# A change to a kernel

A Trainium2 kernel in Tile. Each change is traced through the code before it is run; then its result is given, and at the end why.

## The inputs

From the reference program:

~~~python
D_MODEL = 2048
BATCH = 1
SEQ = 256
DEPTH = 2
DEC_BATCH = 8
DEC_SEQ = 4
PAST_LEN = 2048
PAGE_SIZE = 128
N_MIXERS = 2
N_CONV_LAYERS = (DEPTH + 1) // 2
N_SSM_LAYERS = DEPTH // 2
N_META = 16
D_CONV = D_MODEL
CONV_WIDTH = 3
SSM_GROUP_WIDTH = 16
SSM_GROUPS = D_MODEL // SSM_GROUP_WIDTH
SSM_STATE = 64
D_FF = 4 * D_MODEL
NORM_EPS = 1e-6
kernel_name = "hybrid_shortconv_s5_decoder_step"
~~~

The reference program's inputs, by name, type and shape:

~~~text
x_prompt: float32 [1, 256, 2048]
x_sample: float32 [8, 4, 2048]
state_conv: float32 [1, 8, 2, 2048]
state_ssm_re: float32 [1, 8, 128, 64]
state_ssm_im: float32 [1, 8, 128, 64]
meta_tokens: float32 [16, 2048]
norm_mixer: float32 [2, 2048]
norm_mlp: float32 [2, 2048]
norm_final: float32 [2048]
conv_w_in: float32 [1, 2048, 6144]
conv_w: float32 [1, 3, 2048]
conv_w_out: float32 [1, 2048, 2048]
ssm_lambda_re: float32 [1, 128, 64]
ssm_lambda_im: float32 [1, 128, 64]
ssm_log_step: float32 [1, 128]
ssm_b_re: float32 [1, 128, 64, 16]
ssm_b_im: float32 [1, 128, 64, 16]
ssm_c_re: float32 [1, 128, 16, 64]
ssm_c_im: float32 [1, 128, 16, 64]
ssm_d: float32 [1, 2048]
ssm_glu_w_a: float32 [1, 2048, 2048]
ssm_glu_w_b: float32 [1, 2048, 2048]
mlp_w_up: float32 [2, 2048, 8192]
mlp_w_down: float32 [2, 8192, 2048]
~~~

## The kernel

This version passes the check below. Parts that the changes do not touch are left out, as marked.

~~~python
import math
from contextlib import ExitStack
import concourse.bass as bass
import concourse.tile as tile
from concourse import mybir
from concourse.masks import make_identity
F32 = mybir.dt.float32
F32R = mybir.dt.float32r
I32 = mybir.dt.int32
AF = mybir.ActivationFunctionType
ALU = mybir.AluOpType
PSUM = bass.MemoryType.PSUM
DRAM = bass.MemoryType.DRAM
P = 128
D = 2048
DFF = 8192
NT = D // P
NK = 76
NP = 68
NS = 8
NM = 4
NL = NK - NM
N0 = 4 * NK
N1 = 4 * NL
EPS = 1e-6
LOOK = 2
NRAW = 4
BGOFF = 14
ULAG = 2
WP = 15
EARLY = [(("b", 0), 2), (("a", 0), 2), (("b", 1), 2), (("a", 1), 4), (("b", 2), 6), (("a", 2), 8), (("b", 3), 12)]
LATE = EARLY + [(("a", 3), 0)]
PERSTEP = ((0, 0), (0, 0), (0, 1), (1, 1), (1, 1), (1, 1), (0, 1), (1, 1), (1, 1), (1, 1), (1, 1), (1, 0), (0, 1),
           (1, 1), (1, 1), (1, 0))
class WeightStream:
    def __init__(self, nc, pool, slots):
        self.nc, self.pool, self.slots = nc, pool, slots
        self.raw, self.split = {}, {}
        self.idx = 0
        self.ndma = 0
        self.nprep = 0
        self.limit = len(slots)
    def dma_to(self, n):
        while self.ndma < min(n, self.limit):
            r = self.pool.tile([P, 2, 512], F32, tag="raw", name="raw", bufs=NRAW)
            self.nc.sync.dma_start(out=r, in_=self.slots[self.ndma][0])
            self.raw[self.ndma] = r
            self.ndma += 1
    def prep_to(self, n):
        while self.nprep < min(n, self.limit):
            i = self.nprep
            self.dma_to(i + 1)
            r = self.raw.pop(i)
            hi = self.pool.tile([P, 2, 512], F32R, tag="whi", name="whi", bufs=3)
            lo = self.pool.tile([P, 2, 512], F32R, tag="wlo", name="wlo", bufs=3)
            self.nc.scalar.activation(out=hi, in_=r, func=AF.Copy)
            eng = self.nc.gpsimd if self.slots[i][1] == "pool" else self.nc.vector
            eng.tensor_tensor(out=lo, in0=r, in1=hi.bitcast(F32), op=ALU.subtract)
            self.split[i] = (hi, lo)
            self.nprep += 1
    def take(self):
        i = self.idx
        self.prep_to(i + LOOK + 1)
        self.dma_to(i + LOOK + 1 + NRAW)
        self.idx += 1
        return self.split.pop(i)
def build(ctx, tc, I, O, dbg=None):
    nc = tc.nc
    V, S, G, T = nc.vector, nc.scalar, nc.gpsimd, nc.tensor
    cp = ctx.enter_context(tc.tile_pool(name="cp", bufs=1))
    wp = ctx.enter_context(tc.tile_pool(name="wp", bufs=1))
    rp = ctx.enter_context(tc.tile_pool(name="rp", bufs=1))
    tp = ctx.enter_context(tc.tile_pool(name="tp", bufs=2))
    pp = ctx.enter_context(tc.tile_pool(name="pp", bufs=1, space=PSUM))
    dp = ctx.enter_context(tc.tile_pool(name="dp", bufs=1, space=DRAM))
    ctx.enter_context(tc.manual_schedule())
    banks = pp.tile([P, 4096], F32, name="banks")
    turn = [0]
    def psum():
        turn[0] += 1
        i = (turn[0] - 1) % 7
        return banks[:, i * 512:(i + 1) * 512]
    def psum1():
        return banks[:, 3584:4096]
    slots = []
    def wslot(w, k0, c0, eng="dve"):
        slots.append((w[k0 * P:(k0 + 2) * P, c0:c0 + 512].rearrange("(t p) c -> p t c", p=P), eng))
    def wgroup(w, kts, c0, eng="dve"):
        for k0 in range(kts[0], kts[-1] + 1, 2):
            wslot(w, k0, c0, eng)
    KALL = list(range(NT))
    def wmlp(l):
        up, down = I["mlp_w_up"][l], I["mlp_w_down"][l]
        for f in range(9):
            if f < 8:
                for mg in range(2):
                    wgroup(up, KALL, f * 1024 + mg * 512)
            if f > 0:
                for mg in range(4):
                    wgroup(down, list(range((f - 1) * 8, f * 8)), mg * 512)
    w_in = I["conv_w_in"][0]
    for mg in range(4):
        for off in (D, 2 * D, 0):
            wgroup(w_in, KALL, off + mg * 512)
    for mg in range(4):
        wgroup(I["conv_w_out"][0], KALL, mg * 512)
    wmlp(0)
    gname = {"a": "ssm_glu_w_a", "b": "ssm_glu_w_b"}
    for (n, mg), c in EARLY:
        wgroup(I[gname[n]][0], KALL[:c], mg * 512)
    for (n, mg), c in LATE:
        wgroup(I[gname[n]][0], KALL[c:], mg * 512)
    wmlp(1)
    W = WeightStream(nc, wp, slots)
    tasks = []
    bg = []
    heavy = [True]
    def later(fn, delay=1, front=False):
        if front:
            i = 0
            while i < len(tasks) and tasks[i][2]:
                i += 1
            tasks.insert(i, (W.idx + delay, fn, True))
        else:
            tasks.append((W.idx + delay, fn, False))
    pend = []
    def run_pend():
        p = pend[:]
        pend.clear()
        for f in reversed(p):
            f()
    def pop_tasks(n):
        run_pend()
        if tasks and tasks[0][2] and tasks[0][0] <= W.idx:
            tasks.pop(0)[1]()
            if heavy[0]:
                return
        k = 0
        i = 0
        while i < len(tasks) and k < n:
            if not tasks[i][2] and tasks[i][0] <= W.idx:
                tasks.pop(i)[1]()
                k += 1
            else:
                i += 1
    def flush():
        while tasks or pend:
            run_pend()
            if tasks:
                tasks.pop(0)[1]()
    def slot_order(si, last):
        if last:
            return [(m, kk) for m in range(4) for kk in range(2)]
        order = [(m, kk) for kk in range(2) for m in range(4 if si else 3)]
        if si == 0:
            order += [(3, 0), (3, 1)]
        return order
    def products(ps, kts, rhs, n):
        def mm(m, kk, si, hi, lo):
            xh, xl = rhs(kts[si + kk])
            o = ps[m][:, :n]
            wh, wl = hi[:, kk, m * P:(m + 1) * P], lo[:, kk, m * P:(m + 1) * P]
            T.matmul(out=o, lhsT=wh, rhs=xh, start=si == 0 and kk == 0, stop=False)
            T.matmul(out=o, lhsT=wh, rhs=xl, start=False, stop=False)
            T.matmul(out=o, lhsT=wl, rhs=xh, start=False, stop=si + 2 >= len(kts) and kk == 1)
        return mm
    def group(kts, rhs, n, rate=1, fast=False):
        ps = [psum() for _ in range(4)]
        mm = products(ps, kts, rhs, n)
        for si in range(0, len(kts), 2):
            while si == 0 and len(tasks) > 3 and tasks[3][2]:
                tasks.pop(0)[1]()
            run_pend()
            hi, lo = W.take()
            order = slot_order(si, si + 2 >= len(kts))
            for m, kk in order[:4]:
                mm(m, kk, si, hi, lo)
            pop_tasks(rate)
            for m, kk in order[4:]:
                mm(m, kk, si, hi, lo)
            if len(tasks) > 5 or fast:
                pop_tasks(rate)
            else:
                run_pend()
            if bg:
                f = bg[0]
                if hasattr(f, "__next__"):
                    if next(f, bg) is bg:
                        bg.pop(0)
                else:
                    bg.pop(0)
                    if f is not None:
                        it = f()
                        if hasattr(it, "__next__") and next(it, bg) is not bg:
                            bg.insert(0, it)
        return ps
    ident = cp.tile([P, P], F32, name="ident")
    ones = cp.tile([P, P], F32, name="ones")
    pv = cp.tile([P, P], F32, name="pv")
    a4 = cp.tile([P, 5, 64], F32, name="a4")
    h = cp.tile([P, NT, N0], F32, name="h")
    acc = cp.tile([P, N0], F32, name="acc")
    rstd = cp.tile([P, N0], F32, name="rstd")
    rstd2 = cp.tile([P, N0], F32, name="rstd2")
    one1 = cp.tile([P, 1], F32, name="one1")
    MIX, MLP, FIN, CONV = 0, 32, 64, 80
    def pcol(base, t):
        return pv[:, base + t:base + t + 1]
    V.memset(one1, 1.0)
    V.memset(ones, 1.0)
    make_identity(nc, ident)
    G.memset(acc, 0.0)
    def warm_pe(n):
        ps = psum1()
        for _ in range(n):
            T.matmul(out=ps[:, :P], lhsT=ones, rhs=ones, start=True, stop=True)
    warm_pe(4)
    wc = tp.tile([P, 1], F32, tag="warm", name="wc")
    S.activation(out=wc, in_=one1, func=AF.Sqrt)
    xin = rp.tile([P, 2 * 8 * N0], F32, tag="HID", name="xin", bufs=2)
    xin2 = rp.tile([P, 2 * 8 * N0], F32, tag="HID", name="xin2", bufs=2)
    xc = [xin[:, 0:4096].rearrange("p (j c) -> p j c", j=4), xin2[:, 0:4096].rearrange("p (j c) -> p j c", j=4)]
    big = rp.tile([P, 12000], F32, tag="BIG", name="big")
    vyr = rp.tile([P, 2304], F32, tag="VYR", name="vyr")
    past = big[:, 6400:6656].rearrange("p (t r) -> p t r", t=NT)
    ncv = big[:, 6656:6944].rearrange("p (t r) -> p t r", t=NT)
    meta = I["meta_tokens"].rearrange("(k j) d -> k j d", j=4)
    xpr = I["x_prompt"][0].rearrange("(k j) d -> k j d", j=4)
# ... lines 229 to 231 left out
    def load_xp(c, n):
        nc.sync.dma_start(out=xc[c // 1024][NM:NP, :, c % 1024:c % 1024 + n], in_=xpr[:, :, c:c + n])
# ... lines 234 to 256 left out
    def cols(ap, n):
        v = ap.rearrange("p (j k) -> p j k", j=4)
        return v[:, :, v.shape[2] - n // 4:]
    def square_acc(t, n, eng=None, first=None, tag="sq", late=False):
# ... lines 261 to 264 left out
        if eng is None:
            sq = tp.tile([P, N0], F32, tag=tag, name="sq")
# ... lines 267 to 269 left out
        def add():
            (eng if eng is not None and t < 10 else V).tensor_tensor(out=acc[:, :n], in0=acc[:, :n], in1=sq[:, :n], op=ALU.add)
        if late:
            pend.append(lambda: pend.append(add))
        elif eng is None:
            pend.append(add)
        else:
            add()
    def scale_hi(x, t, n, base):
        S.activation(out=cols(x[:, 0, t, :n], n), in_=cols(h[:, t, :], n), func=AF.Copy, scale=pcol(base, t))
    def scale_lo(x, t, n, base):
        V.scalar_tensor_tensor(out=cols(x[:, 1, t, :n], n), in0=cols(h[:, t, :], n), scalar=pcol(base, t),
                               in1=cols(x[:, 0, t, :n], n).bitcast(F32), op0=ALU.mult, op1=ALU.subtract)
    def norm_tile(x, t, n, base, eng=None):
        square_acc(t, n, eng)
        scale_hi(x, t, n, base)
        pend.append(lambda: scale_lo(x, t, n, base))
    def rsqrt_from(ps, s, y, out, then=None):
        V.tensor_scalar(out=s, in0=ps, scalar1=1.0 / D, scalar2=EPS, op0=ALU.mult, op1=ALU.add)
        S.activation(out=out, in_=s, func=AF.Sqrt)
        def rest():
            V.reciprocal(out=y, in_=out)
            V.tensor_tensor(out=out, in0=y, in1=y, op=ALU.mult)
            V.scalar_tensor_tensor(out=out, in0=out, scalar=-0.5, in1=s, op0=ALU.mult, op1=ALU.mult)
            V.scalar_tensor_tensor(out=out, in0=out, scalar=1.5, in1=y, op0=ALU.add, op1=ALU.mult)
            if then is not None:
                then()
        pend.append(rest)
    def make_rstd(n, then=None):
        ps = psum1()
        T.matmul(out=ps[:, :n], lhsT=ones, rhs=acc[:, :n], start=True, stop=True)
        s = tp.tile([P, N0], F32, tag="sq", name="ns")
        y = tp.tile([P, N0], F32, tag="sq", name="ny")
        rsqrt_from(ps[:, :n], s[:, :n], y[:, :n], rstd[:, :n], then)
    xs = rp.tile([P, 2, NT, N0], F32R, tag="XS", name="xs")
    def params():
        ps = psum1()
        T.transpose(out=ps[:, :32], in_=prow[:32], identity=ident[:32, :32])
        V.tensor_copy(out=pv[:, :32], in_=ps[:, :32])
    def params2():
        ps = psum1()
        T.transpose(out=ps[:, :96], in_=prow2[:96], identity=ident[:96, :96])
        pend.append(lambda: V.tensor_copy(out=pv[:, 32:], in_=ps[:, :96]))
    def load_x(t, ps):
        for j in range(4):
            T.transpose(out=ps[:, j * NK:(j + 1) * NK],
                        in_=xc[t // 8][:NK, j, (t % 8) * P:(t % 8 + 1) * P], identity=ident[:NK, :NK])
        return ps
    def load_cp(t, ps):
        V.tensor_copy(out=h[:, t, :], in_=ps[:, :N0])
        scale_hi(xs, t, N0, MIX)
    def load_tile(t):
        ps = load_x(t, psum1())
        def cp():
            load_cp(t, ps)
            pend.append(lambda: scale_lo(xs, t, N0, MIX))
        pend.append(cp)
    p8 = [load_x(0, psum())]
    params()
    load_cp(0, p8[0])
    for t in range(1, 4):
        p8.append(load_x(t, psum()))
        load_cp(t, p8[t])
        if t == 1:
# ... lines 334 to 337 left out
    for t in range(4, 8):
        p8.append(load_x(t, psum()))
    W.prep_to(3)
    load_cp(4, p8[4])
    def lo_of(*ts):
        pend.append(lambda: [scale_lo(xs, t, N0, MIX) for t in ts])
    def squares(t, n):
        for u in range(t, t + n):
            square_acc(u, N0, G, False)
# ... lines 347 to 352 left out
    def load_past():
        ps = psum1()
        for t in range(NT):
            T.transpose(out=ps[:, t * 16:(t + 1) * 16], in_=scv[:, t * P:(t + 1) * P], identity=ident[:16, :16])
        pend.append(lambda: V.tensor_copy(out=past, in_=ps[:, :256].rearrange("p (t r) -> p t r", t=NT)))
    def rstd_conv():
        make_rstd(N0, lambda: V.tensor_tensor(out=rstd2, in0=rstd, in1=rstd, op=ALU.mult))
    d_b = dp.tile([2, 64, P, 16], F32, name="d_b")
    d_c = dp.tile([2, 64, P, 80], F32, name="d_c")
    d_m1 = dp.tile([NT, 2, 64, 4, 2, 64], F32, name="d_m1")
    d_m2 = dp.tile([NT, 2, 64, 4, 2, 64], F32, name="d_m2")
    d_u = dp.tile([D, N0], F32, name="d_u")
    d_rot = dp.tile([NT, P, 12 * NP], F32, name="d_rot")
    d_t = dp.tile([4, 16, P, 16, 4], F32, name="d_t")
    def prep_tasks():
        L = []
# ... lines 369 to 371 left out
        MAGIC = 12582912.0
        TWO_PI_A, TWO_PI_B = 6.28125, 1.9340515136718750e-3
        TWO_PI_C = 2 * math.pi - TWO_PI_A - TWO_PI_B
        EXPC = [1.0 / math.factorial(k) for k in range(9)]
        def nat(i, n=64):
            return st["vy"][:, i * 64:i * 64 + n]
        def t_alloc():
            st["vy"] = rp.tile([P, 2304], F32, tag="VYR", name="nat")
            st["big"] = rp.tile([P, 12000], F32, tag="BIG", name="prep")
            bg_ = st["big"]
            G.dma_start(out=nat(0), in_=I["ssm_lambda_re"][0])
            G.dma_start(out=nat(1), in_=I["ssm_lambda_im"][0])
            G.dma_start(out=nat(2, 1), in_=I["ssm_log_step"].rearrange("o g -> g o"))
            G.dma_start(out=nat(30, 16), in_=I["ssm_d"][0].rearrange("(g c) -> g c", c=16))
            G.dma_start(out=nat(31, 16), in_=I["norm_mixer"][1].rearrange("(g c) -> g c", c=16))
            G.dma_start(out=bg_[:, 0:1024], in_=I["ssm_b_re"][0].rearrange("g p c -> g (p c)"))
            G.dma_start(out=bg_[:, 1024:2048], in_=I["ssm_b_im"][0].rearrange("g p c -> g (p c)"))
        L.append(t_alloc)
        L += [None] * 3
        def vexp(x, out, ta, tb, tcc):
# ... lines 392 to 405 left out
        def t_exp():
            yield from vexp(nat(2, 1), nat(3, 1), nat(4, 1), nat(5, 1), nat(6, 1))
            yield
            V.tensor_scalar(out=nat(7), in0=nat(0), scalar1=nat(3, 1), scalar2=None, op0=ALU.mult)
            yield from vexp(nat(7), nat(24), nat(4), nat(5), nat(6))
# ... lines 411 to 425 left out
        def cmul(o, a, b):
            t = nat(4)
            V.tensor_tensor(out=nat(o), in0=nat(a), in1=nat(b), op=ALU.mult)
            V.tensor_tensor(out=t, in0=nat(a + 1), in1=nat(b + 1), op=ALU.mult)
            V.tensor_tensor(out=nat(o), in0=nat(o), in1=t, op=ALU.subtract)
            V.tensor_tensor(out=nat(o + 1), in0=nat(a), in1=nat(b + 1), op=ALU.mult)
            V.tensor_tensor(out=t, in0=nat(a + 1), in1=nat(b), op=ALU.mult)
            V.tensor_tensor(out=nat(o + 1), in0=nat(o + 1), in1=t, op=ALU.add)
# ... lines 434 to 453 left out
        def t_wnorm():
            for o, n in ((st["big"][:, 0:1024], 64), (st["big"][:, 1024:2048], 64), (nat(30, 16), 1)):
                v = o.rearrange("g (p c) -> g p c", c=16)
                V.tensor_tensor(out=v, in0=v, in1=nat(31, 16).unsqueeze(1).to_broadcast([P, n, 16]), op=ALU.mult)
                if n > 1:
                    yield
        def t_pow():
            for o, a, b in ((10, 8, 8), (12, 10, 8), (14, 10, 10), (18, 16, 8), (20, 18, 8), (22, 20, 8)):
                cmul(o, a, b)
                if o != 22:
                    yield
        def t_a4():
            ps = psum1()
            for ri in range(2):
                T.transpose(out=ps[:64, ri * P:(ri + 1) * P], in_=nat(14 + ri), identity=ident)
            V.memset(nat(28, P), 0.0)
            for x in range(4):
                T.matmul(out=ps[32 * x:32 * x + 16, 256:256 + P], lhsT=nat(30, 16), rhs=ident, start=True, stop=True)
            yield
            for x in range(4):
                sl = slice(32 * x, 32 * x + 16)
                V.tensor_copy(out=nat(28, 32)[sl].rearrange("r (c s) -> r c s", s=4),
                              in_=ps[sl, 256:256 + P].rearrange("r (c x s) -> r c x s", x=4, s=4)[:, :, x, :])
                V.tensor_copy(out=nat(29, 16)[sl], in_=ident[sl, sl])
            yield
            for g2 in range(2):
                sl = slice(g2 * 64, g2 * 64 + 64)
                re = ps[:64, 0:P].rearrange("p (q g) -> p q g", g=2)[:, :, g2]
                im = ps[:64, P:2 * P].rearrange("p (q g) -> p q g", g=2)[:, :, g2]
                V.tensor_copy(out=a4[sl, 0, :], in_=re)
                V.tensor_copy(out=a4[sl, 1, :], in_=im)
        def t_unit():
            def unit(o, c, s_):
                V.tensor_tensor(out=nat(5), in0=nat(c), in1=nat(c), op=ALU.mult)
                V.tensor_tensor(out=nat(6), in0=nat(s_), in1=nat(s_), op=ALU.mult)
                V.tensor_tensor(out=nat(5), in0=nat(5), in1=nat(6), op=ALU.add)
                V.tensor_scalar(out=nat(5), in0=nat(5), scalar1=-0.5, scalar2=1.5, op0=ALU.mult, op1=ALU.add)
                V.tensor_tensor(out=nat(o), in0=nat(c), in1=nat(5), op=ALU.mult)
                V.tensor_tensor(out=nat(o + 1), in0=nat(s_), in1=nat(5), op=ALU.mult)
            unit(0, 26, 25)
            yield
            cmul(2, 0, 0)
            yield
            cmul(0, 2, 2)
            yield
            unit(0, 0, 1)
            V.tensor_tensor(out=nat(27), in0=nat(24), in1=nat(24), op=ALU.mult)
            V.tensor_tensor(out=nat(27), in0=nat(27), in1=nat(27), op=ALU.mult)
        def t_a4b():
            ps = psum1()
            for x, n in enumerate((27, 0, 1)):
                T.transpose(out=ps[:64, x * P:(x + 1) * P], in_=nat(n), identity=ident)
            yield
            for g2 in range(2):
                sl = slice(g2 * 64, g2 * 64 + 64)
                V.tensor_copy(out=a4[sl, 2:5, :],
                              in_=ps[:64, 0:3 * P].rearrange("p (x q g) -> p x q g", x=3, g=2)[:, :, :, g2])
        L += [t_exp, t_trig, t_abar]
        L.extend([t_wnorm, t_pow, None, t_a4, t_unit, t_a4b])
        def t_w(ri, tau):
            bg_ = st["big"]
            b = [bg_[:, x * 1024:(x + 1) * 1024].rearrange("g (p c) -> g p c", c=16) for x in range(2)]
            tmp = bg_[:, 2048:3072].rearrange("g (p c) -> g p c", c=16)
            wb = bg_[:, 3072:7168].rearrange("g (p t c) -> g p t c", t=4, c=16)
            e = [nat(16 + 2 * tau + x).unsqueeze(2).to_broadcast([P, 64, 16]) for x in range(2)]
            o = wb[:, :, tau, :]
            V.tensor_tensor(out=o, in0=b[ri], in1=e[0], op=ALU.mult)
            yield
            V.tensor_tensor(out=tmp, in0=b[1 - ri], in1=e[1], op=ALU.mult)
            yield
            V.tensor_tensor(out=o, in0=o, in1=tmp, op=ALU.subtract if ri == 0 else ALU.add)
        def t_wm(ri, tau):
            bg_ = st["big"]
            wb = bg_[:, 3072:7168].rearrange("g (p t c) -> g p t c", t=4, c=16)
            mb = bg_[:, 7168:11264].rearrange("g (j c p) -> g j c p", j=4, c=16)
            S.activation(out=mb[:, 3 - tau], in_=wb[:, :, tau, :].rearrange("g p c -> g c p"), func=AF.Copy)
        def t_wout(ri):
            bg_ = st["big"]
            G.dma_start(out=d_b[ri].rearrange("p g c -> g p c"),
                        in_=bg_[:, 3072:7168].rearrange("g (p t c) -> g p t c", t=4, c=16)[:, :, 0, :])
        def t_m1out(ri, a):
            for g in (2 * a, 2 * a + 1):
                G.dma_start(out=d_m1[:, g % 2, :, g // 2, ri, :],
                            in_=st["big"][g::8, 7168:11264].rearrange("t (x p) -> t x p", p=64))
        for ri in range(2):
            for tau in range(4):
                L.append(lambda ri=ri, tau=tau: t_w(ri, tau))
            L += [None]
            for tau in range(4):
                L.append(lambda ri=ri, tau=tau: t_wm(ri, tau))
            L += [None, lambda ri=ri: t_wout(ri)]
            L += [lambda ri=ri, a=a: t_m1out(ri, a) for a in range(4)]
            L += [None] * 6
        def t_cload():
            bg_ = st["big"] = rp.tile([P, 12000], F32, tag="BIG", name="prep2")
            G.dma_start(out=bg_[:, 0:1024], in_=I["ssm_c_re"][0].rearrange("g c p -> g (c p)"))
            G.dma_start(out=bg_[:, 1024:2048], in_=I["ssm_c_im"][0].rearrange("g c p -> g (c p)"))
        def t_cneg():
            bg_ = st["big"]
            S.activation(out=bg_[:, 1024:2048], in_=bg_[:, 1024:2048], func=AF.Copy, scale=-1.0)
        L.extend([t_cload, None, None, None, t_cneg])
        def cbuf(ri, hf):
            off = 4096 + ((ri * 2 + hf) % 2) * 2560
            return st["big"][:, off:off + 2560].rearrange("g (p x) -> g p x", p=32)
        def t_m2(ri, hf, i):
            bg_ = st["big"]
            ps_ = slice(hf * 32, hf * 32 + 32)
            c = [bg_[:, x * 1024:(x + 1) * 1024].rearrange("g (c p) -> g p c", c=16)[:, ps_, :] for x in range(2)]
            if i == 0:
                o = cbuf(ri, hf)[:, :, 0:16]
                S.activation(out=o, in_=c[ri], func=AF.Copy)
                return
            o = cbuf(ri, hf)[:, :, 16:80].rearrange("g p (c i) -> g p c i", i=4)[:, :, :, i - 1]
            tmp = bg_[:, 2048:2560].rearrange("g (p c) -> g p c", c=16)
            a = [nat(8 + 2 * (i - 1) + x)[:, ps_].unsqueeze(2).to_broadcast([P, 32, 16]) for x in range(2)]
            V.tensor_tensor(out=o, in0=c[ri], in1=a[0], op=ALU.mult)
            yield
            V.tensor_tensor(out=tmp, in0=c[1 - ri], in1=a[1], op=ALU.mult)
            yield
            V.tensor_tensor(out=o, in0=o, in1=tmp, op=ALU.add if ri == 0 else ALU.subtract)
        def t_m2out(ri, hf, a):
            cb = cbuf(ri, hf)
            ps_ = slice(hf * 32, hf * 32 + 32)
            if a == 0:
                G.dma_start(out=d_c[ri].rearrange("p g x -> g p x")[:, ps_, :], in_=cb)
            for g in (2 * a, 2 * a + 1):
                G.dma_start(out=d_m2[:, g % 2, ps_, g // 2, ri, :],
                            in_=cb[g::8, :, 16:80])
        for ri in range(2):
            for hf in range(2):
                for i in range(5):
                    L.append(lambda ri=ri, hf=hf, i=i: t_m2(ri, hf, i))
                    L += [None] * (i == 0)
                for a in range(4):
                    L.append(lambda ri=ri, hf=hf, a=a: t_m2out(ri, hf, a))
        L += [None] * 4
        def t_kalloc():
            st["big"] = rp.tile([P, 12000], F32, tag="BIG", name="prep3")
        def kld(c):
            off = (c % 2) * 1536
            b = st["big"]
            return (b[:, off:off + 256].rearrange("r (g c) -> r g c", g=16),
                    b[:, off + 256:off + 1536].rearrange("r (g x) -> r g x", g=16))
        def t_kload(c):
            wl, cl = kld(c)
            gs = slice(c * 16, c * 16 + 16)
            G.dma_start(out=wl, in_=d_b.rearrange("r p g c -> (r p) g c")[:, gs, :])
            G.dma_start(out=cl, in_=d_c.rearrange("r p g x -> (r p) g x")[:, gs, :])
        def toep(j):
            return st["big"][:, 3072 + j * 2048:5120 + j * 2048].rearrange("r (g e i) -> r g e i", e=16, i=4)
        def t_kmm(c):
            wl, cl = kld(c)
            wf = st["big"][:, (c % 2) * 1536:(c % 2) * 1536 + 272]
            ps = psum1()
            for s_ in range(4):
                for x in range(4):
                    g = x * 4 + s_
                    T.matmul(out=ps[32 * x:32 * x + 32, s_ * 80:(s_ + 1) * 80], lhsT=wf[:, g * 16:g * 16 + 32],
                             rhs=cl[:, g, :], start=True, stop=True)
            def ev():
                v = ps[:, :320].rearrange("r (s x) -> r s x", s=4)
                S.activation(out=toep(0)[:, c * 4:c * 4 + 4, :, 0], in_=v[:, :, 0:16], func=AF.Copy)
                S.activation(out=toep(0)[:, c * 4:c * 4 + 4, :, 1:4],
                             in_=v[:, :, 16:80].rearrange("r s (e i) -> r s e i", i=4)[:, :, :, 0:3], func=AF.Copy)
            pend.append(ev)
        def t_d():
            tmp = st["big"][:, 0:512].rearrange("r (g e) -> r g e", e=16)
            G.tensor_tensor(out=tmp, in0=nat(29, 16).unsqueeze(1).to_broadcast([P, 32, 16]),
                            in1=nat(28, 32).unsqueeze(2).to_broadcast([P, 32, 16]), op=ALU.mult)
            G.tensor_tensor(out=toep(0)[:, :, :, 0], in0=toep(0)[:, :, :, 0], in1=tmp, op=ALU.add)
            G.memset(st["big"][:, 5120:11264], 0.0)
        def t_shift(j):
            S.activation(out=toep(j)[:, :, :, j:4], in_=toep(0)[:, :, :, 0:4 - j], func=AF.Copy)
        def t_tout(j):
            dst = d_t[j].rearrange("c (k x s) e i -> c x k (s e i)", x=4, s=4)
            for x in range(4):
                G.dma_start(out=dst[:, x],
                            in_=toep(j)[32 * x:32 * x + 16].rearrange("r (k s) e i -> r k (s e i)", s=4))
        def rot_buf(u):
            return st["big"][:, 6656 + (u % 2) * 1632:6656 + (u % 2 + 1) * 1632]
        def t_rot(u):
            e = rot_buf(u).rearrange("p (q x k) -> p q x k", x=3, k=NP)
            t1, t2 = (st["big"][:, 9920 + i * 512:10432 + i * 512].rearrange("p (q x k) -> p q x k", q=8, x=2)
                      for i in range(2))
            G.memset(e[:, :, 0, 0:1], 1.0)
            G.memset(e[:, :, 1, 0:1], 0.0)
            V.tensor_copy(out=e[:, :, 0:2, 1], in_=a4[:, 3:5, u * 8:u * 8 + 8].rearrange("p x q -> p q x"))
            for n in (1, 2, 4, 8, 16, 32, 64):
                m = min(n, NP - 1 - n)
                src = e[:, :, 0:2, 1:1 + m]
                cn, sn = (e[:, :, x, n:n + 1].unsqueeze(2).to_broadcast([P, 8, 2, m]) for x in range(2))
                a, b = t1[:, :, :, :m], t2[:, :, :, :m]
                V.tensor_tensor(out=a, in0=src, in1=cn, op=ALU.mult)
                V.tensor_tensor(out=b, in0=src[:, :, ::-1], in1=sn, op=ALU.mult)
                if n == 32:
                    yield
                V.tensor_tensor(out=e[:, :, 0, n + 1:n + 1 + m], in0=a[:, :, 0], in1=b[:, :, 0], op=ALU.subtract)
                V.tensor_tensor(out=e[:, :, 1, n + 1:n + 1 + m], in0=a[:, :, 1], in1=b[:, :, 1], op=ALU.add)
                if n in (4, 8, 16):
                    yield
            S.activation(out=e[:, :, 2, :], in_=e[:, :, 1, :], func=AF.Copy, scale=-1.0)
        def t_rotout(u):
            G.dma_start(out=d_rot[2 * u:2 * u + 2].rearrange("t p x -> p t x"),
                        in_=rot_buf(u).rearrange("p (t x) -> p t x", t=2))
        L.append(t_kalloc)
        L += [lambda: t_kload(0), lambda: t_kload(1)]
        L += [None] * 12
        for c in range(8):
            L.append(lambda c=c: t_kmm(c))
            if c < 6:
                L.append(lambda c=c: t_kload(c + 2))
            L += [lambda c=c: t_rot(c), lambda c=c: t_rotout(c)]
        L += [t_d, lambda: t_tout(0)]
        for j in range(1, 4):
            L += [lambda j=j: t_shift(j), lambda j=j: t_tout(j)]
        return L
    ct = [big[:, i * 304:(i + 1) * 304] for i in range(4)]
    vx = [big[:, 1216 + i * 456:1216 + (i + 1) * 456].rearrange("p (b k) -> p b k", b=6) for i in range(4)]
    z = [None, None]
    def rhs_of(x):
        return lambda kt: (x[:, 0, kt, :], x[:, 1, kt, :])
    def rhs_hid(b):
        return lambda kt: (b[kt // 8][:, 0, kt % 8, :], b[kt // 8][:, 1, kt % 8, :])
    def split(src, dh, dl):
        S.activation(out=dh, in_=src, func=AF.Copy)
        pend.append(lambda: V.tensor_tensor(out=dl, in0=src, in1=dh.bitcast(F32), op=ALU.subtract))
    def ev_c(t, i, ps):
        if t < 4:
            S.activation(out=ct[i], in_=ps[:, :N0], func=AF.Copy)
        else:
            V.tensor_tensor(out=ct[i], in0=ps[:, :N0], in1=rstd2, op=ALU.mult)
    def ev_h(t, i, ps):
        v = vx[i]
        vn = v[:, 2:6, :].rearrange("p b k -> p (b k)")
        V.tensor_tensor(out=vn, in0=ps[:, :N0], in1=ct[i], op=ALU.mult)
        if t < 4:
            V.tensor_tensor(out=vn, in0=vn, in1=rstd2, op=ALU.mult)
        G.tensor_copy(out=v[:, 0:2, 1:NP], in_=v[:, 4:6, 0:NP - 1])
        G.memset(v[:, 0:2, 0:1], 0.0)
        G.tensor_copy(out=v[:, 0:2, NP:NK], in_=past[:, t, :].rearrange("p (b s) -> p b s", b=2))
        G.tensor_copy(out=ncv[:, t, :].rearrange("p (b k) -> p b k", b=2), in_=v[:, 4:6, NP - 1:NK])
    def taps(t, i):
        v = vx[i].rearrange("p b k -> p (b k)")
        c = ct[i]
        S.activation(out=c, in_=v[:, 0:N0], func=AF.Copy, scale=pcol(CONV, t))
        def rest():
            for w in (1, 2):
                V.scalar_tensor_tensor(out=c, in0=v[:, w * NK:w * NK + N0], scalar=pcol(CONV + 16 * w, t), in1=c,
                                       op0=ALU.mult, op1=ALU.add)
            V.tensor_tensor(out=c, in0=c, in1=rstd, op=ALU.mult)
        pend.append(rest)
    def ev_b(t, i, ps):
        c1 = tp.tile([P, N0], F32, tag="ea", name="c1")
        V.tensor_tensor(out=c1, in0=ps[:, :N0], in1=ct[i], op=ALU.mult)
        zt = z[t // 8]
        split(c1, zt[:, 0, t % 8, :], zt[:, 1, t % 8, :])
    for mg in range(4):
        for part in range(3):
            if mg == 0 and part == 0:
                later(rstd_conv, 7)
            ps = group(KALL, rhs_of(xs), N0, fast=mg == 0 and part == 0)
            if mg % 2 == 0 and part == 2:
                z[mg // 2] = rp.tile([P, 2, 8, N0], F32R, tag="HID", name="z", bufs=2)
            for i in range(4):
                t = mg * 4 + i
                if part == 0:
                    later(lambda t=t, i=i, p=ps[i]: ev_c(t, i, p), front=True)
                    if mg == 0 and i == 3:
                        later(params2)
                        later(load_past)
                elif part == 1:
                    later(lambda t=t, i=i, p=ps[i]: ev_h(t, i, p), front=True)
                    later(lambda t=t, i=i: taps(t, i), 2 + i)
                else:
                    later(lambda t=t, i=i, p=ps[i]: ev_b(t, i, p), front=True)
    def h_add(t, ps, n):
        hv = cols(h[:, t, :], n)
        V.tensor_tensor(out=hv, in0=hv, in1=cols(ps[:, :n], n), op=ALU.add)
    cvt = [None]
    def conv_state_out(c):
        if c == 0:
            cvt[0] = rp.tile([P, 2304], F32, tag="VYR", name="cvt")
        cv = cvt[0]
        ps = psum1()
        for t in range(4):
            T.transpose(out=ps[:18, t * P:(t + 1) * P], in_=ncv[:, c * 4 + t, :], identity=ident)
        def ev():
            S.activation(out=cv[:18, c * 512:(c + 1) * 512], in_=ps[:18, :512], func=AF.Copy)
            if c == 3:
                for b in range(2):
                    G.dma_start(out=O[2][0, 0, b:b + 1, :], in_=cv[b * 9:b * 9 + 1, :D])
                    G.dma_start(out=O[5][0, :, b, :], in_=cv[b * 9 + 1:b * 9 + 9, :D])
        pend.append(ev)
    xs_mlp = rp.tile([P, 2, NT, N0], F32R, tag="XS", name="xs_m0")
    def ev_out(x, t, ps, n, base):
        h_add(t, ps, n)
        norm_tile(x, t, n, base)
    bg += [None] * BGOFF + prep_tasks()
    for mg in range(4):
        ps = group(KALL, rhs_hid(z), N0)
        for i in range(4):
            later(lambda t=mg * 4 + i, p=ps[i]: ev_out(xs_mlp, t, p, N0, MLP), front=True)
        if mg == 0:
            for c in range(4):
                later(lambda c=c: conv_state_out(c))
    if dbg and dbg.get("stage") == 1:
        flush()
        nc.sync.dma_start(out=dbg["h"], in_=h)
        return
    def ev_up(hb, i, ps, n):
        zt = tp.tile([P, N0], F32, tag="ea", name="zt")
        V.tensor_tensor(out=zt[:, :n], in0=ps[:, :n], in1=rstd[:, :n], op=ALU.mult)
        at = tp.tile([P, N0], F32, tag="eb", name="at")
        V.scalar_tensor_tensor(out=at[:, :n], in0=zt[:, :n], scalar=0.0, in1=zt[:, :n], op0=ALU.max, op1=ALU.mult)
        split(at[:, :n], hb[:, 0, i, :n], hb[:, 1, i, :n])
    def mlp(x, n, base, last_ev):
        later(lambda: make_rstd(n), 5)
        hb = [None] * 8
        for f in range(9):
            if f < 8:
                hb[f] = rp.tile([P, 2, 8, N0], F32R, tag="HID", name="hid", bufs=2)
                for mg in range(2):
                    ps = group(KALL, lambda kt: (x()[:, 0, kt, :n], x()[:, 1, kt, :n]), n)
                    for i in range(4):
                        later(lambda b=hb[f], k=mg * 4 + i, p=ps[i]: ev_up(b, k, p, n), front=True)
            if f > 0:
                b = hb[f - 1]
                for mg in range(4):
                    ps = group(range(8), lambda kt: (b[:, 0, kt, :n], b[:, 1, kt, :n]), n)
                    for i in range(4):
                        t = mg * 4 + i
                        later(lambda t=t, p=ps[i]: h_add(t, p, n), front=True)
                        if f == 8 and mg == 3:
                            last_ev(t)
                    if f == 8 and mg < 3:
                        for i in range(4):
                            last_ev(mg * 4 + i)
    ssm = {}
    gh = [None, None]
    def ssm_alloc():
        xr = ssm["xr"] = rp.tile([P, 2 * NT * N0], F32, tag="XS", name="ssm_xr")
        vy = rp.tile([P, 2304], F32, tag="VYR", name="vy")
        b = ssm["big"] = rp.tile([P, 12000], F32, tag="BIG", name="ssm_big")
        ssm["m1"] = [xr[:, i * 512:(i + 1) * 512].rearrange("p (n m) -> p n m", m=64) for i in range(4)]
        ssm["m2"] = [xr[:, 2048 + i * 512:2560 + i * 512].rearrange("p (n m) -> p n m", m=64) for i in range(3)]
        ssm["tt"] = [xr[:, 3584 + i * 256:3840 + i * 256].rearrange("p (n m) -> p n m", m=64) for i in range(2)]
        ssm["rot"] = [xr[:, 4096 + i * 816:4096 + (i + 1) * 816] for i in range(3)]
        ssm["tmp"] = [xr[:, 6544 + i * 544:6544 + (i + 1) * 544] for i in range(3)]
        ssm["yt"] = [xr[:NK, 8176 + i * 512:8688 + i * 512] for i in range(2)]
        sel = ssm["sel"] = xr[:, 9200:9712].rearrange("p (j m) -> p j m", j=4)
        ssm["S"] = [vy[:, i * 608:(i + 1) * 608].rearrange("p (q r k) -> p q r k", q=4, r=2) for i in range(2)]
        ssm["rho"] = [vy[:, 1216 + i * 544:1760 + i * 544] for i in range(2)]
        ssm["sg"] = [vy[:, i * N1:(i + 1) * N1] for i in range(8)]
        ssm["part"] = b[:, 0:32 * N1].rearrange("p (a n) -> p a n", n=N1)
        ssm["U"] = b[:, 4608:4608 + 64 * NK].rearrange("p (q k) -> p q k", q=64)
        ssm["st"] = [b[:, 8064 + i * 512:8576 + i * 512] for i in range(2)]
        ssm["F0"] = b[:, 9472:10624].rearrange("p (s r q) -> p s r q", s=9, r=2)
        ssm["H0"] = b[:, 10624:11648].rearrange("p (s r q) -> p s r q", s=8, r=2)
        ssm["fin"] = [b[:, 9472:10624], b[:, 10624:11776]]
        G.memset(vy, 0.0)
        G.memset(sel, 0.0)
        for j in range(4):
            for g2 in range(2):
                G.memset(sel[:, j, g2 * 64 + j * 16:g2 * 64 + j * 16 + 16], 1.0)
        for t in range(2):
            load_m1(t)
            load_rot(t)
        load_m1(2)
        load_rot(2)
        for t in range(2):
            load_t(t)
            load_m2(t)
        load_m1(3)
        load_m2(2)
        ssm["h0"] = b[:, 0:1024].rearrange("p (r a x) -> p r a x", r=2, a=4)
        for ri, n in enumerate(("state_ssm_re", "state_ssm_im")):
            nc.sync.dma_start(out=ssm["h0"][:, ri],
                              in_=I[n][0].rearrange("(a b) (q g) p -> (b q) a (g p)", a=4, g=2))
    def ssm_h0(ri):
        ps = psum()
        for a in range(4):
            T.transpose(out=ps[:, a * P:(a + 1) * P], in_=ssm["h0"][:, ri, a, :], identity=ident)
        pv_ = ps[:, :512].rearrange("p (s q) -> p s q", s=NS)
        return lambda: S.activation(out=ssm["H0"][:, :, ri, :], in_=pv_, func=AF.Copy)
    def u_out(t):
        nc.sync.dma_start(out=d_u[t * P:(t + 1) * P, :], in_=h[:, t, :])
    def u_in(ta, tb):
        v = d_u.rearrange("(q g c) (j k) -> g j c q k", g=2, c=16, j=4)
        for g2 in range(2):
            for j in range(4):
                r = g2 * 64 + j * 16
                nc.sync.dma_start(out=ssm["U"][r:r + 16, ta * 4:tb * 4, :], in_=v[g2, j][:, ta * 4:tb * 4, :])
    HALF = (slice(0, 64), slice(64, 128))
    def load_m1(t):
        nc.sync.dma_start(out=ssm["m1"][t % 4], in_=d_m1[t].rearrange("g x q r p -> (g x) (q r) p"))
    def load_m2(t):
        nc.sync.dma_start(out=ssm["m2"][t % 3], in_=d_m2[t].rearrange("g x q r p -> (g x) (q r) p"))
    def load_t(t):
        for g2, g in enumerate(HALF):
            nc.sync.dma_start(out=ssm["tt"][t % 2][g],
                              in_=d_t.rearrange("j c g e i -> (j c) g (e i)")[:, t * 8 + g2:t * 8 + 8:2, :])
    def load_rot(t):
        nc.sync.dma_start(out=ssm["rot"][t % 3], in_=d_rot[t])
    xbank = [banks[:, o:o + 1024].rearrange("p (q x) -> p q x", q=4) for o in (2048, 1024)]
    ybank = [banks[:NK, 3072 + g * 512:3328 + g * 512] for g in range(2)]
    cbank = banks[:, 3072:3072 + N0].rearrange("p (i k) -> p i k", i=4)
    GBANK = (0, 1, 2, 3)
    def xst(t):
        return xbank[t == 1][:, :, 0:2 * NK].rearrange("p q (r k) -> p q r k", r=2)
    def st_m1(t):
        m = ssm["m1"][t % 4]
        x = xst(t)
        for q in range(4):
            for r in range(2):
                for g in HALF:
                    T.matmul(out=x[g, q, r, :], lhsT=m[g, q * 2 + r, :], rhs=ssm["U"][g, t * 4 + q, :],
                             start=True, stop=True)
        if t + 4 < NT:
            load_m1(t + 4)
    def v3(ap):
        return ap.rearrange("p (q r k) -> p q r k", q=4, r=2)
    def rot_of(t):
        e = ssm["rot"][t % 3].rearrange("p (q x k) -> p q x k", q=4, x=3)
        return e[:, :, 0:1, :].to_broadcast([P, 4, 2, NP]), e[:, :, 1:3, :]
    def st_samples(t):
        qs = slice(t * 4, t * 4 + 4)
        S.activation(out=ssm["F0"][:, 1:9, :, qs].rearrange("p s r q -> p q r s"), in_=xst(t)[:, :, :, NP:NK], func=AF.Copy)
        S.activation(out=ssm["S"][t % 2][:, :, :, NP:NK], in_=ssm["H0"][:, :, :, qs].rearrange("p s r q -> p q r s"),
                     func=AF.Copy)
    def rho_fill(t):
        S.activation(out=v3(ssm["rho"][t % 2])[:, :, :, 1:],
                     in_=a4[:, 2, t * 4:t * 4 + 4].unsqueeze(2).unsqueeze(3).to_broadcast([P, 4, 2, NP - 1]), func=AF.Copy)
# ... lines 886 to 906 left out
    def st_scan_samples():
        x, y = (s_.rearrange("p (s q) -> p s q", s=NS) for s_ in ssm["st"])
        src = ssm["H0"]
        ar, ai = (a4[:, k, :].unsqueeze(1).to_broadcast([P, NS, 64]) for k in (0, 1))
        for ri in range(2):
            d = ssm["F0"][:, 1:9, ri]
            G.tensor_tensor(out=x, in0=ar, in1=src[:, :, ri], op=ALU.mult)
            G.tensor_tensor(out=y, in0=ai, in1=src[:, :, 1 - ri], op=ALU.mult)
            G.tensor_tensor(out=x, in0=x, in1=y, op=ALU.subtract if ri == 0 else ALU.add)
            G.tensor_tensor(out=d, in0=d, in1=x, op=ALU.add)
    def st_t(t):
        for q in range(4):
            for g2, g in enumerate(HALF):
                T.matmul(out=ybank[g2][:, q * 64:(q + 1) * 64], lhsT=ssm["U"][g, t * 4 + q, :], rhs=ssm["tt"][t % 2][g, q, :],
                         start=q == 0, stop=False)
        if t + 2 < NT:
            load_t(t + 2)
    def st_y(t):
        for n in range(8):
            q, r = n // 2, n % 2
            for g2, g in enumerate(HALF):
                T.matmul(out=ybank[g2][:, q * 64:(q + 1) * 64], lhsT=ssm["S"][t % 2][g, q, r, :], rhs=ssm["m2"][t % 3][g, n, :],
                         start=False, stop=n == 7)
        if t + 3 < NT:
            load_m2(t + 3)
        y = ssm["yt"][t % 2].rearrange("k (i q g e) -> k g i q e", i=4, q=4, g=2)
        for g2 in range(2):
            S.activation(out=y[:, g2], in_=ybank[g2].rearrange("k (q e i) -> k i q e", q=4, i=4), func=AF.Copy)
    ready = [0]
    def st_c(t):
        y = ssm["yt"][t % 2].rearrange("k (i x) -> k i x", i=4)
        for i in range(4):
            T.transpose(out=cbank[:, i, :], in_=y[:, i, :], identity=ident[:NK, :NK])
        gt = tp.tile([P, N0], F32, tag="eb", name="gt")
        S.activation(out=gt[:, :N1].rearrange("p (i k) -> p i k", i=4), in_=cbank[:, :, NM:], func=AF.Gelu_apprx_tanh)
        gt_hi, gt_lo = g_at(t)
        S.activation(out=gt_hi, in_=gt[:, :N1], func=AF.Copy)
        def lo():
            V.tensor_tensor(out=gt_lo, in0=gt[:, :N1], in1=gt_hi.bitcast(F32), op=ALU.subtract)
            ready[0] = t + 1
        return lo
    def g_at(t):
        if gh[t // 8] is None:
            gh[t // 8] = rp.tile([P, NT, N1], F32R, tag="HID", name=f"g{t // 8}", bufs=2)
        return gh[t // 8][:, t % 8, :], gh[t // 8][:, 8 + t % 8, :]
    def warm_table(func):
        w = tp.tile([P, 1], F32, tag="warm", name="warm")
        S.activation(out=w, in_=one1, func=func)
    alloc_done = [False]
    def ssm_pre(t):
        def sa():
            if not alloc_done[0]:
                ssm_alloc()
                alloc_done[0] = True
            square_acc(t, N0, tag="ea" if t % 2 else "sq", late=t > 11)
            if t == 5:
                warm_table(AF.Sqrt)
            u_out(t)
            if t == 7:
                later(lambda: u_in(0, 8), ULAG, True)
        later(sa, 1, t > 11)
# ... lines 968 to 985 left out
    def scale_u(t):
        u = ssm["U"][:, t * 4:t * 4 + 4, :]
        V.tensor_tensor(out=u, in0=u, in1=rT.unsqueeze(1).to_broadcast([P, 4, NK]), op=ALU.mult)
    part = ssm["part"]
    pslot = {g: i for i, (g, c) in enumerate(LATE)}
    def rhs_g(kt):
        return g_at(kt)
    nbank = [0]
    def early():
        for (n, mg), c in EARLY:
            kts = KALL[:c]
            ps = []
            for _ in range(4):
                k = GBANK[nbank[0] % 4]
                nbank[0] += 1
                ps.append(banks[:, k * 512:(k + 1) * 512])
            mm = products(ps, kts, rhs_g, N1)
            for si in range(0, c, 2):
# ... lines 1004 to 1012 left out
        for _ in range(4):
            k = GBANK[nbank[0] % 4]
            nbank[0] += 1
            first.append(banks[:, k * 512:(k + 1) * 512])
        mm = products(first, kts, rhs_g, N1)
        for si in range(0, len(kts), 2):
# ... lines 1019 to 1022 left out
    def warm_pe0(n):
        for _ in range(n):
            T.matmul(out=banks[:, 0:P], lhsT=ones, rhs=ones, start=True, stop=True)
# ... lines 1026 to 1029 left out
    def run_slots(n):
        while n and need[0] is not None and need[0] <= ready[0]:
            need[0] = next(work, None)
            n -= 1
        return n
# ... lines 1035 to 1070 left out
    def fin_tr(a):
        ps = psum1()
        n = 4 if a < 2 else 1
        for s in range(n):
            T.transpose(out=ps[:, s * P:(s + 1) * P], in_=fin[0][:, (a * 4 + s) * P:(a * 4 + s + 1) * P], identity=ident)
        S.activation(out=fin[1][:, a * 512:a * 512 + n * P], in_=ps[:, :n * P], func=AF.Copy)
        if a == 2:
            fv = fin[1].rearrange("r (s x) -> r s x", s=9)
            for ri in range(2):
                rows = slice(ri * 64, ri * 64 + 64)
                G.dma_start(out=O[3 + ri][0, 0].rearrange("(q g) p -> q (g p)", g=2), in_=fv[rows, 0, :])
                G.dma_start(out=O[6 + ri][0].rearrange("s (q g) p -> q s (g p)", g=2), in_=fv[rows, 1:9, :])
# ... lines 1083 to 1086 left out
    def ev_gb(mg, i, ps, pt):
        sg = ssm["sg"][(mg % 2) * 4 + i]
        V.tensor_tensor(out=pt, in0=pt, in1=ps[:, :N1], op=ALU.add)
        S.activation(out=sg, in_=pt, func=AF.Sigmoid)
    def ev_ga(mg, i, ps, pt):
        t = mg * 4 + i
        sg = ssm["sg"][(mg % 2) * 4 + i]
        if pt is not None:
            V.tensor_tensor(out=pt, in0=pt, in1=ps[:, :N1], op=ALU.add)
        V.tensor_tensor(out=sg, in0=sg, in1=ps[:, :N1] if pt is None else pt, op=ALU.mult)
        hv = cols(h[:, t, :], N1)
        V.tensor_tensor(out=hv, in0=hv, in1=cols(sg, N1), op=ALU.add)
        tasks.append((W.idx, lambda: norm_l1(t), False))
    def norm_l1(t):
        if xs_l1[0] is None:
            xs_l1[0] = rp.tile([P, 2, NT, N0], F32R, tag="XS", name="xs_m1")
        norm_tile(xs_l1[0], t, N1, MLP + 16)
# ... lines 1104 to 1109 left out
    def fin_ev(t):
        def fe():
            if "xf" not in fb:
                fb["xf"] = rp.tile([P, 2 * NT * N0], F32, tag="XS", name="xf")
                fb["out"] = rp.tile([P, 12000], F32, tag="BIG", name="yout")
                warm_table(AF.Sqrt)
            square_acc(t, N1, tag="ea" if t % 2 else "sq", late=t > 11)
            S.activation(out=cols(fb["xf"][:, t * N1:(t + 1) * N1], N1), in_=cols(h[:, t, :], N1), func=AF.Copy,
                         scale=pcol(FIN, t))
        later(fe, 1, t > 11)
# ... lines 1120 to 1145 left out
_INS = ["x_prompt", "x_sample", "state_conv", "state_ssm_re", "state_ssm_im", "meta_tokens",
# ... lines 1147 to 1149 left out
_OUTS = [(1, 256, D), (8, 4, D), (1, 1, 2, D), (1, 1, 128, 64), (1, 1, 128, 64),
         (1, 8, 2, D), (1, 8, 128, 64), (1, 8, 128, 64)]
def kernel(**inputs):
# ... lines 1153 to 1157 left out
    for n in _INS:
        a = np.ascontiguousarray(inputs[n])
        arrays[f"in_{n}"] = a
        ins[n] = nc.dram_tensor(f"in_{n}", a.shape, mybir.dt.from_np(a.dtype), kind="ExternalInput").ap()
    for i, s in enumerate(_OUTS):
        outs.append(nc.dram_tensor(f"out_{i}", s, F32, kind="ExternalOutput").ap())
# ... lines 1164 to 1168 left out
~~~

## The check

Each version is built for the chip and then run in the instruction-level simulator with its race detector on. The run must end, and the outputs must be finite and agree with the reference within bounds. A version can fail by a data race, a semaphore race, a deadlock, NaN or inf, wrong values, a read of memory that it has not written, or a refusal by the build. The simulator fills memory that was never written with NaN and refuses most reads of bytes that still belong to an earlier tile. Tile gives a tile its slot at its first write; tiles of one tag take their slots in the order in which the code first writes them, while other ready work may be reordered; a deadlock over slots is found when the kernel is built. The race detector takes semaphore waits and drains, with what follows from them, as order. Queue order serves between TensorE's matmuls and transposes, except in the row-tile case below; on another engine it does not order a compute instruction's write after an earlier compute instruction's read, whatever the distance. It also counts as data races, when nothing orders them, two engines on one PSUM bank and 32-partition quadrant, reads included; two matmuls from different row tiles of one tiling mode into one bank and quadrant; and two Pool instructions in which different Q7 cores both read or both write the same 16 partitions, the cores being counted from each operand's start partition. A wait on an engine's compute instruction covers its earlier compute instructions. Most reads of SBUF or PSUM bytes last written under another tensor's name are refused, padding included.

## Change 1, to the kernel above

~~~diff
--- before.py
+++ after.py
@@ -25,7 +25,7 @@
 EPS = 1e-6
 LOOK = 2
 NRAW = 4
-BGOFF = 14
+BGOFF = 12
 ULAG = 2
 WP = 15
 EARLY = [(("b", 0), 2), (("a", 0), 2), (("b", 1), 2), (("a", 1), 4), (("b", 2), 6), (("a", 2), 8), (("b", 3), 12)]
@@ -660,9 +660,12 @@
         L += [None] * 12
         for c in range(8):
             L.append(lambda c=c: t_kmm(c))
-            if c < 6:
-                L.append(lambda c=c: t_kload(c + 2))
-            L += [lambda c=c: t_rot(c), lambda c=c: t_rotout(c)]
+            L.append(lambda c=c: t_rot(c))
+            def t_io(c=c):
+                t_rotout(c)
+                if c < 6:
+                    t_kload(c + 2)
+            L.append(t_io)
         L += [t_d, lambda: t_tout(0)]
         for j in range(1, 4):
             L += [lambda j=j: t_shift(j), lambda j=j: t_tout(j)]
~~~

### Trace

1. The diff by hunk.
- `BGOFF = 14` becomes 12. The list `bg` gets twelve `None` entries before `prep_tasks()`, so every background task, beginning with `t_alloc` (tags "VYR" and "BIG"), is traced two weight slots earlier.
- In the `for c in range(8)` loop, `t_kload(c + 2)` moves from just after `t_kmm(c)` to after `t_rotout(c)`, inside one function `t_io`. It touches the halves at (c%2)*1536 of `prep3`, `rot_buf`, `d_rot`, `d_b` and `d_c`.

2. Second hunk: is each load traced before its use? For c=0 the order is kmm(0), rot(0), then io(0) = rotout(0) and kload(2). Next come kmm(1), rot(1), io(1) = rotout(1) and kload(3), then kmm(2). In the middle, io(3) loads 5 before kmm(5). At the end, io(5) loads 7, and c=6 and 7 load nothing. kload(c+2) overwrites the half that kmm(c) read, and it is traced after it. `def t_io(c=c)` binds c at definition. `t_io` is not a generator and returns None, so `hasattr(it, "__next__")` is false and it is popped once.

3. Do regions collide there? The load half ends at column 3072. `rot_buf` covers 6656 to 9920, the temporaries 9920 to 10944, and `toep(0)` 3072 to 5120. The rotation does not touch the load halves, and tracked dependencies order the DMAs against the matmul reads. This hunk closes. `t_d` reuses columns 0:512 only after kmm(7).

4. First hunk: when is `t_alloc` traced? `group` consumes one `bg` entry at the end of each slot. `KALL` has 16 tiles, so a group is 8 slots. Counting slots from the start of the conv-out groups, `None` entries fill slots 1 to 12 and `t_alloc` is called at the end of slot 13, inside mg=1 (slots 9 to 16). Before the change it was slot 15.

5. Who still uses the old tiles then? `ncv = big[:, 6656:6944]` is in the first "BIG" tile, and `cvt` is a "VYR" tile. Both tags are in `rp`, with bufs=1. `conv_state_out(c)` reads `ncv`, and its `ev` writes `cv`. For c == 3 it also issues `G.dma_start(out=O[2]...)` and O[5] from `cv`. The four calls are queued after mg=0 by `later`, due at X+1, where X is `W.idx` after slot 8.

6. Is the queue otherwise empty at that point? The last conv-in group leaves four front `ev_b` tasks. The taps of mg=3 were queued one group earlier with delays 2 to 5 and drain during its eight slots. The `ev_b` tasks drain in slots 1 to 3. Eight tasks therefore stand before slot 9: ev_out 0..3 (front), then state 0..3. A leftover would only make the state tasks later.

7. Slot 9: `tasks[3][2]` is true, so ev_out(0) runs and 7 remain. `take` makes `W.idx` X+1. `pop_tasks(1)` runs ev_out(1) and returns because `heavy[0]` is true, leaving 6. `len(tasks) > 5` holds, so a second call runs ev_out(2), leaving 5. Slot 10: ev_out(3) runs, leaving 4, and the other branch is only `run_pend()`. Slot 11: state 0. Slot 12: state 1. Slot 13: state 2, whose `ev` runs in the closing `run_pend()`. Slot 14: state 3 and its `ev`.

8. Does this count agree with the passing code? With 14, `t_alloc` at the end of slot 15 follows state 3 and its DMAs of slot 14. With 12, it comes at the end of slot 13, before state 3.

9. What follows? `t_alloc` creates `nat` and writes it by `G.dma_start(out=nat(0), ...)`. That first write needs the single "VYR" slot, held by `cvt`. `cvt` is released only after all its accessors, among them the slot-14 copy `cv[:18, 1536:2048]` and the output DMAs. Those DMAs are issued on the same GpSimd queue, after the `nat` DMA, under `tc.manual_schedule()`. The `nat` write waits for `cvt`, and the last users of `cvt` stand behind it.

10. Is "BIG" in the same state? `bg_[:, 0:1024]` is the first write of `prep`, while the transposes of `ncv[:, 12 + t, :]` in state 3 are still to come. The old `big` cannot be released first. This is a second cycle of the same kind.

11. Could an omitted line delay `t_alloc`? Three of the omitted lines in `prep_tasks` stand before its helpers; the others are inside helpers. `L.append(t_alloc)` is the first printed append, and nothing printed adds a delay.

12. Weighing: the kload move is sound. Moving `t_alloc` ahead of `conv_state_out(3)` asks for the only "VYR" and "BIG" slots while their holders have later accessors. This is independent of timing, and the builder should meet it as a slot deadlock. A read of a released tile is the lesser alternative.

Verdict before the run: it deadlocks (chance of passing: 5 in 100).

### Result

The version deadlocked.

~~~text
DeadlockException: Deadlock detected!
Tile nat_3860 (needed by I-3862, InstDMACopy from kernel.py::382) is waiting for a slot of tag 'VYR' of pool 'rp' (bufs=1); all of that tag's slots are held by cvt_3772.
Tile raw_4018 (needed by I-4019, InstDMACopy from kernel.py::46) is waiting for a slot of tag 'raw' (without tag= or offset=, a tile's tag is its name) of pool 'wp' (bufs=4); all of that tag's slots are held by raw_3873, raw_3912, raw_3942, raw_3978.
If the tiles on a line above must be live at the same time, raise bufs= for their tag or give some of them another tag.
  line 1167, in kernel: with tile.TileContext(nc) as tc, ExitStack() as ctx:
~~~

## Trying a fix

Steps 7 to 9 found it: `nat_3860` is the `nat` of `t_alloc`, and `cvt_3772` still awaits `conv_state_out(3)`. `BGOFF = 12` set it off. Queuing the state tasks before the conv-out loop also frees "BIG" (step 10). The `raw` line names weight buffers, likely stalled as a consequence.

~~~diff
--- before.py
+++ after.py
@@ -753,11 +753,10 @@
         norm_tile(x, t, n, base)
     bg += [None] * BGOFF + prep_tasks()
+    for c in range(4):
+        later(lambda c=c: conv_state_out(c))
     for mg in range(4):
         ps = group(KALL, rhs_hid(z), N0)
         for i in range(4):
             later(lambda t=mg * 4 + i, p=ps[i]: ev_out(xs_mlp, t, p, N0, MLP), front=True)
-        if mg == 0:
-            for c in range(4):
-                later(lambda c=c: conv_state_out(c))
     if dbg and dbg.get("stage") == 1:
         flush()
~~~

Four `ev_b` and four state tasks enter slot 1; three `ev_b` run there and one in slot 2. States run in slots 3 to 6, with `ncv` complete and their copies and DMAs traced before `t_alloc` in slot 13. The remaining risk is the earlier `t_a4`, which holds `psum1()` across yields and could meet `make_rstd`; left-out yields prevent an exact count, but that window is short. Chance of passing: 86 in 100.

The patched version passed the check.

The run confirms the order: the build completes and the check passes with `BGOFF = 12` and `t_io` kept; the patched version was not run on a chip. The patch cures the fault for the check and gives up no part of the change, only the old place of the state tasks behind `ev_out`. The feared `t_a4` clash did not show; `t_a4` and `t_a4b` still keep `psum1()` across yields, a place to guard.

## Why change 1 failed

The deciding rule is that a tile takes its slot at its first write and, with bufs=1, the old holder's accessors must not stand behind that write. The stated slot rule and the message's count of one slot give it. Under `manual_schedule()` the last output copies of `cvt` stood behind the waiting `nat(0)` copy on the GpSimd queue. Before the change, `BGOFF = 14` protected these lines by putting `t_alloc` at the end of slot 15, one slot after state 3.

On a chip. The build stops while the instructions are being ordered, so no program exists and nothing reaches a chip.

The trace in hindsight. The verdict was right. Steps 7 to 9 decided it, and the recount agrees: eight tasks before slot 9, four after slot 10, state 3 in slot 14, `t_alloc` in slot 13.

Step 10 goes too far in calling "BIG" a second cycle of the same kind. The accessors of the old `big` still to come are the TensorE transposes of `ncv` in state 3, and these do not stand behind the waiting copies on the GpSimd queue. The first write of `prep` would have to wait for them, but the printed code shows no cycle through that tag alone. The message does not name "BIG" either. In the patched version all reads of `ncv` are traced by slot 6, before `t_alloc`, so the run does not test that step.

The load order of steps 2 and 3 was exercised by the patched version, which passed with it, though together with the other hunk and not alone. The `raw` line of the message was not foreseen.

To carry over. When a change shifts the start of background work that takes over a bufs=1 tag, count slot by slot whether the old tile's last accessors are traced before the new tile's first write. If some are not, ask whether under `manual_schedule()` they stand behind that write, or behind work that waits for it, on a queue; if they do, there is a cycle.
